# A change to a kernel

A Trainium2 kernel in Tile. Each change is traced through the code before it is run; then its result is given, and at the end why.

## The inputs

From the reference program:

~~~python
D_MODEL = 1024
BATCH = 1
SEQ = 1024
DEPTH = 1
MEM_LEN = 256
HG_HEADS = 4
HG_DK = 128
HG_DV = 128
HG_WIDTH = HG_HEADS * HG_DV
HG_CHUNK = 64
SG_GROUPS = 4
SG_DIM = 128
SG_WIDTH = SG_GROUPS * SG_DIM
SG_CHUNK = 128
MIX_WIDTH = HG_WIDTH + SG_WIDTH
IN_WIDTH = 4 * HG_WIDTH + 2 * SG_WIDTH
X_HEADS = 4
X_HEAD_DIM = D_MODEL // X_HEADS
D_FF = 2816
ALPHA = (2.0 * DEPTH) ** 0.25
BETA = (8.0 * DEPTH) ** -0.25
LN_EPS = 1e-5
kernel_name = "hybrid_hgrn2_sgu_macaron_deepnorm"
_drawn_inputs = setup_inputs
def setup_inputs(seed: int = 0) -> dict:
    key = jax.random.key(seed)
    ks = iter(jax.random.split(key, 48))
    L = DEPTH
    def nrm(shape, scale):
        return jax.random.normal(next(ks), shape, jnp.float32) * scale
    def gain(shape):
        return 1.0 + nrm(shape, 0.05)
    def bias(shape):
        return nrm(shape, 0.01)
    d_in = D_MODEL ** -0.5
    f_in = D_FF ** -0.5
    return {
        "x": nrm((BATCH, SEQ, D_MODEL), 1.0),
        "mem": nrm((BATCH, MEM_LEN, D_MODEL), 1.0),
        "ffn1_w_gate": nrm((L, D_MODEL, D_FF), d_in),
        "ffn1_w_up": nrm((L, D_MODEL, D_FF), d_in),
        "ffn1_w_down": nrm((L, D_FF, D_MODEL), f_in * BETA),
        "ln1_g": gain((L, D_MODEL)),
        "ln1_b": bias((L, D_MODEL)),
        "w_in": nrm((L, D_MODEL, IN_WIDTH), d_in),
        "hg_lb_logits": nrm((DEPTH + 1, HG_HEADS, HG_DK), 0.5),
        "hg_norm_g": gain((L, HG_DV)),
        "sg_ln_g": gain((L, SG_GROUPS, SG_DIM)),
        "sg_ln_b": bias((L, SG_GROUPS, SG_DIM)),
        "sg_w_s": nrm((L, SG_GROUPS, SG_CHUNK, SG_CHUNK), SG_CHUNK ** -0.5),
        "sg_b_s": gain((L, SG_GROUPS, SG_CHUNK)),
        "w_out": nrm((L, MIX_WIDTH, D_MODEL), (MIX_WIDTH ** -0.5) * BETA),
        "ln2_g": gain((L, D_MODEL)),
        "ln2_b": bias((L, D_MODEL)),
        "mem_ln_g": gain((L, D_MODEL)),
        "mem_ln_b": bias((L, D_MODEL)),
        "xa_w_q": nrm((L, D_MODEL, D_MODEL), d_in),
        "xa_w_k": nrm((L, D_MODEL, D_MODEL), d_in),
        "xa_w_v": nrm((L, D_MODEL, D_MODEL), d_in * BETA),
        "xa_w_o": nrm((L, D_MODEL, D_MODEL), d_in * BETA),
        "ln3_g": gain((L, D_MODEL)),
        "ln3_b": bias((L, D_MODEL)),
        "ffn2_w_gate": nrm((L, D_MODEL, D_FF), d_in),
        "ffn2_w_up": nrm((L, D_MODEL, D_FF), d_in),
        "ffn2_w_down": nrm((L, D_FF, D_MODEL), f_in * BETA),
        "ln4_g": gain((L, D_MODEL)),
        "ln4_b": bias((L, D_MODEL)),
    }
def setup_inputs(seed=0):
    import zlib
    import numpy as np
    out = dict(_drawn_inputs(seed))
    spreads = {}
    factors = {'ln1_b': 4.805,
     'hg_norm_g': 5.016,
     'sg_ln_g': 7.085,
     'sg_ln_b': 30.206,
     'sg_b_s': 5.238,
     'ln2_b': 5.637,
     'mem_ln_g': 8.0,
     'mem_ln_b': 41.0,
     'ln3_b': 5.657,
     'ln4_b': 5.86}
    for name, (base, spread) in spreads.items():
        noise = np.random.default_rng([zlib.crc32(name.encode()), seed]).standard_normal(out[name].shape)
        drawn = base * np.exp(spread * noise) if base else spread * noise
        out[name] = __import__('jax').numpy.asarray(drawn.astype(out[name].dtype))
    for name, factor in factors.items():
        out[name] = (out[name] * factor).astype(out[name].dtype)
    return out
~~~

## The kernel

This version passes the check below. Parts that the changes do not touch are left out, as marked.

~~~python
from contextlib import ExitStack
from functools import partial
import concourse.bass as bass
import concourse.tile as tile
from concourse import mybir
from concourse._compat import with_exitstack
F32 = mybir.dt.float32
F32R = mybir.dt.float32r
I32 = mybir.dt.int32
AF = mybir.ActivationFunctionType
ALU = mybir.AluOpType
AX = mybir.AxisListType
P = 128
D = 1024
T = 1024
KT = D // P
NT = T // P
HALF = T // 2
DFF = 2816
NF = DFF // P
MEM = 256
H = 4
CH = 128
ALPHA = 2.0 ** 0.25
EPS = 1e-5
LEVELS = [64, 32, 16, 8, 4, 2, 1]
@with_exitstack
def hybrid_layer_kernel(ctx: ExitStack, tc: tile.TileContext, a, out):
    nc = tc.nc
    PSUM = bass.MemoryType.PSUM
    const = ctx.enter_context(tc.tile_pool(name="const", bufs=1))
    xpool = ctx.enter_context(tc.tile_pool(name="xpool", bufs=1))
    wpool = ctx.enter_context(tc.tile_pool(name="wpool", bufs=5))
    gpool = ctx.enter_context(tc.tile_pool(name="gpool", bufs=22))
    small = ctx.enter_context(tc.tile_pool(name="small", bufs=8))
    psum = ctx.enter_context(tc.tile_pool(name="psum", bufs=1, space=PSUM))
    dram = ctx.enter_context(tc.tile_pool(name="dram", bufs=1, space=bass.MemoryType.DRAM))
    def gt(name, shape=(P, 1024), dtype=F32):
        return gpool.tile(list(shape), dtype, tag="g", name=name)
    def sm(name, shape):
        n = 1
        for d in shape[1:]:
            n *= d
        flat = small.tile([P, 24], F32, tag="sm", name=name)[:, 0:n]
        if len(shape) == 3:
            return flat.rearrange("p (i j) -> p i j", i=shape[1])
        return flat
    def ps_mm(name):
        return psum.tile([P, 512], F32, tag="mm", bufs=8, name=name)
    ps_tr = ps_mm
    flows = []
    def spawn(flow):
        if next(flow, StopIteration) is not StopIteration:
            flows.append(flow)
    def tick():
        flows[:] = [f for f in flows if next(f, StopIteration) is not StopIteration]
    def drain():
        while flows:
            tick()
    ident = const.tile([P, P], F32, name="ident")
    nc.gpsimd.memset(ident, 0.0)
    nc.gpsimd.affine_select(out=ident, in_=ident, compare_op=ALU.not_equal, fill=1.0,
                            base=0, pattern=[[-1, P]], channel_multiplier=1)
    mhalf = const.tile([P, 16], F32, name="mhalf")
    nc.gpsimd.memset(mhalf, -0.5)
    xh = [xpool.tile([P, KT, HALF], F32R, name=f"xh{i}") for i in range(2)]
    xl = [xpool.tile([P, KT, HALF], F32R, name=f"xl{i}") for i in range(2)]
    lops = dram.tile([7, NF // 2, P, HALF], F32, name="lops")
    rops = dram.tile([2, NF // 2, P, HALF], F32, name="rops")
    res = [dram.tile([T, D], F32, name=f"res{i}") for i in range(3)]
    def split(src, hi, lo):
        nc.scalar.activation(hi, src, AF.Copy)
        nc.vector.tensor_tensor(lo, src, hi.bitcast(F32), op=ALU.subtract)
    def load_raw(view, name):
        raw = wpool.tile([P] + list(view.shape[1:]), F32, tag="raw", bufs=3, name=f"{name}_r")
        nc.sync.dma_start(raw, view)
        return raw
    def split_w(raw, name):
        hi = wpool.tile(list(raw.shape), F32R, tag="whi", bufs=6, name=f"{name}_h")
        lo = wpool.tile(list(raw.shape), F32R, tag="wlo", bufs=5, name=f"{name}_l")
        split(raw, hi, lo)
        return hi, lo
    def load_split(view, name):
        return split_w(load_raw(view, name), name)
    def mm3(ps, lh, ll, rh, rl, first, last):
        nc.tensor.matmul(ps, lh, rh, start=first, stop=False)
        nc.tensor.matmul(ps, lh, rl, start=False, stop=False)
        nc.tensor.matmul(ps, ll, rh, start=False, stop=last)
    def wcol(w, c):
        return w[:, c * P:(c + 1) * P].rearrange("(kt p) c -> p kt c", p=P)
    def feat_part(ps, wt, half, t0, n):
        wh, wl = wt
        for k in range(KT):
            mm3(ps[:, t0:t0 + n], wh[:, k, :], wl[:, k, :], xh[half][:, k, t0:t0 + n],
                xl[half][:, k, t0:t0 + n], k == 0, k == KT - 1)
    def feat_group(wt, half, name):
        ps = ps_mm(name)
        feat_part(ps, wt, half, 0, HALF)
        return ps
    def to_xT(h_tile, tt, ks, name, keep=None):
        half, c0 = tt // 4, (tt % 4) * P
        for j in range(0, len(ks), 4):
            pt = ps_tr(f"pt_{name}_{j}")
            for q in range(4):
                nc.tensor.transpose(pt[:, q * P:(q + 1) * P],
                                    h_tile[:, (j + q) * P:(j + q + 1) * P], ident)
            k0 = ks[j]
            ptv = pt.rearrange("p (q t) -> p q t", q=4)
            split(ptv, xh[half][:, k0:k0 + 4, c0:c0 + P], xl[half][:, k0:k0 + 4, c0:c0 + P])
            if keep is not None:
                for i in range(2):
                    key = (k0 // 4, half, i)
                    if key not in keep:
                        keep[key] = gt(f"xf{k0 // 4}{half}{i}_{name}", (P, 2, HALF))
                    nc.scalar.activation(keep[key][:, :, c0:c0 + P], ptv[:, 2 * i:2 * i + 2, :], AF.Copy)
    def rsqrt_eps(dst, src, n, name, scale=None):
        ve = sm(f"ve_{name}", [P, n])
        if scale is None:
            nc.gpsimd.tensor_scalar(ve, src, EPS, None, op0=ALU.add)
        else:
            nc.gpsimd.tensor_scalar(ve, src, scale, EPS, op0=ALU.mult, op1=ALU.add)
        nc.gpsimd.tensor_tensor(dst, ve, mhalf[:, 0:n], op=ALU.pow)
    def load_bc(g, b, name):
        gb = gt(f"g_{name}")
        bb = gt(f"b_{name}")
        nc.sync.dma_start(gb, g.partition_broadcast(P))
        nc.sync.dma_start(bb, b.partition_broadcast(P))
        return gb, bb
    def layer_norm(y, gb, bb, name):
        stt = sm(f"st_{name}", [P, 2, 6])
        for j in range(2):
            nc.vector.bn_stats(stt[:, j, :], y[:, j * 512:(j + 1) * 512])
        mv = sm(f"mv_{name}", [P, 2])
        nc.vector.bn_aggr(mv, stt)
        rs = sm(f"rs_{name}", [P, 1])
        rsqrt_eps(rs, mv[:, 1:2], 1, name)
        nc.vector.scalar_tensor_tensor(y, y, mv[:, 0:1], gb, op0=ALU.subtract, op1=ALU.mult)
        nc.vector.scalar_tensor_tensor(y, y, rs[:, 0:1], bb, op0=ALU.mult, op1=ALU.add)
    def residual_norm(tt, lag, y, res_src, gb, bb, dst, make_xT, name, keep=None):
        r = gt(f"r_{name}")
        nc.sync.dma_start(r, res_src[tt * P:(tt + 1) * P, :])
        if isinstance(y, list):
            for dh in range(2):
                sl = slice(dh * 512, (dh + 1) * 512)
                nc.vector.scalar_tensor_tensor(r[:, sl], r[:, sl], ALPHA, y[dh], op0=ALU.mult, op1=ALU.add)
        else:
            nc.vector.scalar_tensor_tensor(r, r, ALPHA, y, op0=ALU.mult, op1=ALU.add)
        layer_norm(r, gb, bb, name)
        nc.sync.dma_start(dst[tt * P:(tt + 1) * P, :], r)
        if make_xT:
            for _ in range(lag):
                yield
            to_xT(r, tt, list(range(KT)), name, keep)
        yield
    def down_group(w, nk, grp, operand, res_src, gb, bb, dst, make_xT, name, keep=None):
        acc = {tt: [ps_mm(f"acc_{name}_{tt}_{dh}") for dh in range(2)] for tt in grp}
        for k in range(nk):
            wh, wl = load_split(w[k * P:(k + 1) * P, :], f"wd_{name}_{grp[0]}_{k}")
            ops = operand(grp, k)
            for tt in grp:
                oh, ol = ops[tt]
                for dh in range(2):
                    sl = slice(dh * 512, (dh + 1) * 512)
                    mm3(acc[tt][dh], oh, ol, wh[:, sl], wl[:, sl], k == 0, k == nk - 1)
            yield
        for i, tt in enumerate(grp):
            spawn(residual_norm(tt, 2 + i, acc[tt], res_src, gb, bb, dst, make_xT, f"{name}_{tt}", keep))
    def run(flow):
        for _ in flow:
            tick()
    def xT_operand(grp, k):
        return {tt: (xh[tt // 4][:, k, (tt % 4) * P:(tt % 4 + 1) * P],
                     xl[tt // 4][:, k, (tt % 4) * P:(tt % 4 + 1) * P]) for tt in grp}
    def half_sl(hf):
        return slice(hf * HALF, (hf + 1) * HALF)
    def x_combos(xf, name):
        tc_ = {p: [] for p in (4, 5, 6, 7)}
        for j in range(2):
# ... lines 179 to 183 left out
            for p, t in ((6, b22), (5, b11), (7, b12), (4, b21)):
                hi = gt(f"xc{p}h_{name}_{j}", (P, 2, HALF), F32R)
                lo = gt(f"xc{p}l_{name}_{j}", (P, 2, HALF), F32R)
                split(t, hi, lo)
                tc_[p].append((hi, lo))
        def rhs(p, k):
            if p in tc_:
                hi, lo = tc_[p][k // 2]
                return hi[:, k % 2, :], lo[:, k % 2, :]
            hf, kb = {1: (0, 0), 2: (0, 1), 3: (1, 1)}[p]
            return xh[hf][:, kb * 4 + k, :], xl[hf][:, kb * 4 + k, :]
        return rhs
    def w_combos(w, f1, f2, name):
# ... lines 197 to 204 left out
        s4 = wpool.tile([P, KT, P], F32R, tag="whi", bufs=6, name=f"{name}_4")
# ... lines 206 to 211 left out
    def strassen(wc, rhs, name):
# ... lines 213 to 215 left out
        def product(p):
            ps = ps_mm(f"st_{name}_{p}")
            wh, wl = wc[p]
            for k in range(4):
                rh, rl = rhs(p, k)
                mm3(ps, wh[:, k, :], wl[:, k, :], rh, rl, k == 0, k == 3)
            tick()
            return ps
        nc.scalar.activation(b0, product(1), AF.Copy)
        nc.vector.tensor_tensor(t0, b0, product(2), op=ALU.add)
        nc.scalar.activation(t1, product(3), AF.Copy)
        yield top, bot
        nc.scalar.activation(b1, product(5), AF.Copy)
        nc.vector.tensor_tensor(t1, t1, b1, op=ALU.add)
# ... lines 230 to 233 left out
        nc.vector.tensor_tensor(b0, b0, product(4), op=ALU.subtract)
        yield
    def ffn(wg, wu, wd, g, b, res_src, dst, make_xT, xf, name, fetch=None, between=(), before=None):
        wts = {}
        hts = {}
        def weights(f, i):
            if (f, i) not in wts:
                wts[f, i] = load_split(wcol((wg, wu)[i], f), f"w{'gu'[i]}_{name}_{f}")
            return wts[f, i]
        for f, hf in ((0, 0), (1, 0), (0, 1), (1, 1)):
            if (f, hf) == (0, 1):
                drain()
                if before is not None:
                    before()
            if hf == 0:
                hts[f] = gt(f"hb_{name}_{f}", (P, T))
            ps = [None, None]
            parts = 1 if fetch is None or f or hf else 2
            for part in range(parts):
                if fetch is not None and f == 0:
                    fetch(hf, part)
                for i in range(2):
                    if part == 0:
                        ps[i] = ps_mm(f"p{'gu'[i]}_{name}_{f}_{hf}")
                    feat_part(ps[i], weights(f, i), hf, part * HALF // parts, HALF // parts)
                    tick()
            s = hts[f][:, half_sl(hf)]
            nc.scalar.activation(s, ps[0], AF.Silu)
            nc.vector.scalar_tensor_tensor(s, ps[1], 0.5, s, op0=ALU.mult, op1=ALU.mult)
        store_h(0, [hts[i].rearrange("p (h t) -> p h t", h=2) for i in range(2)],
                [gt(f"hs_{name}_{i}", (P, 2, HALF)) for i in range(2)])
        rhs = None
        for i, stage in enumerate(between):
            if i == len(between) - 1:
                rhs = x_combos(xf, name)
            stage()
        rhs = rhs or x_combos(xf, name)
        for f in range(2, NF, 2):
            g2 = strassen(w_combos(wg, f, f + 1, f"wg_{name}_{f}"), rhs, f"g{name}_{f}")
            gts = next(g2)
            if f > 2:
                next(g2)
            u2 = strassen(w_combos(wu, f, f + 1, f"wu_{name}_{f}"), rhs, f"u{name}_{f}")
            uts = next(u2)
            if f == 2:
                next(g2)
            for t in gts:
                nc.scalar.activation(t, t, AF.Silu)
            next(u2)
            for i in range(2):
                nc.vector.scalar_tensor_tensor(gts[i], uts[i], 0.5, gts[i], op0=ALU.mult, op1=ALU.mult)
            store_h(f // 2, gts, uts)
        gb, bb = load_bc(g, b, name)
        down(wd, res_src, gb, bb, dst, make_xT, name)
    SLOT = {1: 0, 5: 1, 6: 2, 2: 3, 4: 4, 7: 5, 3: 6}
    def store_h(kp, h, tmp):
        a11, a21, a12, a22 = h[0][:, 0], h[0][:, 1], h[1][:, 0], h[1][:, 1]
        nc.vector.tensor_tensor(tmp[0][:, 0], a21, a22, op=ALU.add)
        nc.vector.tensor_tensor(tmp[0][:, 1], tmp[0][:, 0], a11, op=ALU.subtract)
        nc.vector.tensor_tensor(tmp[1][:, 0], a11, a21, op=ALU.subtract)
        nc.vector.tensor_tensor(tmp[1][:, 1], a12, tmp[0][:, 1], op=ALU.subtract)
        nc.sync.dma_start(lops[1:3, kp].rearrange("s p t -> p s t"), tmp[0])
        nc.sync.dma_start(lops[5:7, kp].rearrange("s p t -> p s t"), tmp[1])
        nc.sync.dma_start(lops[3:5, kp].rearrange("s p t -> p s t"), h[1])
        nc.sync.dma_start(lops[0, kp], a11)
    def down(wd, res_src, gb, bb, dst, make_xT, name):
# ... lines 300 to 303 left out
        def right(ps, k):
# ... lines 305 to 317 left out
            elif ps == (3, 7):
                r = wpool.tile([P, 2, HALF], F32, tag="raw", bufs=3, name=f"{n}_r")
                for i in range(2):
                    nc.sync.dma_start(r[:, i], wv[1 - i, k][:, HALF:])
                nc.vector.tensor_tensor(r[:, 1], r[:, 0], r[:, 1], op=ALU.subtract)
            else:
                r = load_raw(rops[1, k:min(k + 2, nk)].rearrange("k p d -> p k d"), n)
            return split_w(r, n)
        def left(ps, k):
            s0 = min(SLOT[p] for p in ps)
            src = lops[s0:s0 + 2, k] if len(ps) == 2 else lops[s0, k:min(k + 2, nk)]
            shape = (P, src.shape[0], HALF)
            raw, hi, lo = (gt(f"a{i}_{name}_{ps[0]}_{k}", shape, dt)
                           for i, dt in (("r", F32), ("h", F32R), ("l", F32R)))
            nc.sync.dma_start(raw, src.rearrange("s p t -> p s t"))
            split(raw, hi, lo)
            return hi, lo
        def products(*ps):
            banks = {p: [ps_mm(f"dp_{name}_{p}_{t}") for t in range(4)] for p in ps}
            for k in range(nk):
                i = k % 2 if len(ps) == 1 else 0
                if i == 0:
                    rh, rl = right(ps, k)
                    lh, ll = left(ps, k)
                for j, p in enumerate(ps):
                    r = i if len(ps) == 1 else j
                    l = i if len(ps) == 1 else SLOT[p] - min(SLOT[q] for q in ps)
                    for t in range(4):
                        ts = slice(t * P, (t + 1) * P)
                        mm3(banks[p][t], lh[:, l, ts], ll[:, l, ts], rh[:, r, :], rl[:, r, :],
                            k == 0, k == nk - 1)
                if len(ps) == 2 or i == 1:
                    tick()
            return [banks[p] for p in ps]
        def finish(half, tiles):
            for t in range(4):
                tt = half * 4 + t
                spawn(residual_norm(tt, 2 + t, tiles[t].rearrange("p h d -> p (h d)"), res_src, gb, bb,
                                    dst, make_xT, f"{name}_{tt}"))
        p1, p5 = products(1, 5)
        for t in range(4):
            nc.scalar.activation(top[t][:, 0], p1[t], AF.Copy)
        for t in range(4):
            nc.scalar.activation(bot[t][:, 1], p5[t], AF.Copy)
# ... lines 362 to 379 left out
    kv_dram = [dram.tile([2, P, 1024], F32, name=f"kv{i}") for i in range(2)]
    mT = {}
    def mem_norm():
        gb, bb = load_bc(a["mem_ln_g"][0], a["mem_ln_b"][0], "mem")
        mT["h"] = [gt(f"mTh{j}", (P, 4, MEM), F32R) for j in range(2)]
        mT["l"] = [gt(f"mTl{j}", (P, 4, MEM), F32R) for j in range(2)]
        ms = []
        for mt in range(2):
            m = gt(f"mem{mt}")
            nc.sync.dma_start(m, a["mem"][0, mt * P:(mt + 1) * P, :])
            layer_norm(m, gb, bb, f"mem{mt}")
            ms.append(m)
        yield
        yield
        for mt, m in enumerate(ms):
            for j in range(2):
                pt = ps_tr(f"ptm{mt}_{j}")
                for q in range(4):
                    nc.tensor.transpose(pt[:, q * P:(q + 1) * P],
                                        m[:, (j * 4 + q) * P:(j * 4 + q + 1) * P], ident)
                split(pt.rearrange("p (q t) -> p q t", q=4), mT["h"][j][:, :, mt * P:(mt + 1) * P],
                      mT["l"][j][:, :, mt * P:(mt + 1) * P])
    def mem_keys():
        for c in range(KT):
            wh, wl = load_split(wcol(a["xa_w_k"][0], c), f"wk{c}")
            ps = ps_mm(f"psk{c}")
            for k in range(KT):
                mm3(ps[:, :MEM], wh[:, k, :], wl[:, k, :], mT["h"][k // 4][:, k % 4, :],
                    mT["l"][k // 4][:, k % 4, :], k == 0, k == KT - 1)
            if c % 4 == 0:
                kt = gt(f"k{c}", (P, 4, MEM))
            nc.scalar.activation(kt[:, c % 4, :], ps[:, :MEM], AF.Copy)
            if c % 4 == 3:
                nc.sync.dma_start(kv_dram[0][c // 4], kt.rearrange("p c m -> p (c m)"))
            tick()
    def mem_values():
        acc = [[ps_mm(f"psv{m}_{dh}") for dh in range(2)] for m in range(2)]
        for k in range(KT):
            wh, wl = load_split(a["xa_w_v"][0, k * P:(k + 1) * P, :], f"wv{k}")
            for m in range(2):
                for dh in range(2):
                    sl = slice(dh * 512, (dh + 1) * 512)
                    ms = slice(m * P, (m + 1) * P)
                    mm3(acc[m][dh], mT["h"][k // 4][:, k % 4, ms], mT["l"][k // 4][:, k % 4, ms],
                        wh[:, sl], wl[:, sl], k == 0, k == KT - 1)
            tick()
        for m in range(2):
            v = gt(f"v{m}")
            for dh in range(2):
                nc.scalar.activation(v[:, dh * 512:(dh + 1) * 512], acc[m][dh], AF.Copy)
            nc.sync.dma_start(kv_dram[1][m], v)
    x = a["x"][0]
    xf1, xf2 = {}, {}
    xts = {}
    def load_x(tts):
        for tt in tts:
            xts[tt] = gt(f"x_{tt}")
            nc.sync.dma_start(xts[tt], x[tt * P:(tt + 1) * P, :])
    def fetch_x(hf, part):
        if hf == 1:
            return
        if part == 0:
            load_x((0, 1))
        else:
            load_x((2, 3, 4, 5, 6, 7))
            for tt in range(4, NT):
                spawn(late_x(xts[tt], tt))
        for tt in (0, 1) if part == 0 else (2, 3):
            to_xT(xts[tt], tt, list(range(KT)), f"x{tt}", xf1)
    def late_x(xt, tt):
        for _ in range(tt - 3):
            yield
        to_xT(xt, tt, list(range(KT)), f"x{tt}", xf1)
    def start_mem():
        spawn(mem_norm())
    ffn(a["ffn1_w_gate"][0], a["ffn1_w_up"][0], a["ffn1_w_down"][0],
        a["ln1_g"][0], a["ln1_b"][0], x, res[0], True, xf1, "f1", fetch_x,
        (mem_keys, mem_values), before=start_mem)
    lbt = const.tile([P, H], F32, name="lbt")
    oml = const.tile([P, H], F32, name="oml")
# ... lines 460 to 474 left out
    lbc = const.tile([P, H], F32, name="lbc")
    nc.vector.tensor_scalar(lbc, lbt, 2.0 ** -60, None, op0=ALU.max)
    lmask = const.tile([P, len(LEVELS), 64], F32, name="lmask")
    nc.gpsimd.memset(lmask, 1.0)
    for li, B in enumerate(LEVELS):
        m = lmask[:, li, :].rearrange("p (n r) -> p n r", r=B)
        n = 64 // B
# ... lines 482 to 485 left out
    wsT = const.tile([P, H, P], F32, name="wsT")
# ... lines 487 to 494 left out
    ones = const.tile([P, P], F32, name="ones")
    nc.gpsimd.memset(ones, 1.0)
    sgc = const.tile([P, 2, H], F32, name="sgc")
# ... lines 498 to 503 left out
    sbias = const.tile([P, H, P], F32, name="sbias")
# ... lines 505 to 507 left out
    ngb = const.tile([P, P], F32, name="ngb")
    nc.sync.dma_start(ngb, a["hg_norm_g"][0].partition_broadcast(P))
    w_in = a["w_in"][0]
    state = const.tile([P, H, P], F32, name="state")
    NC2 = NT // 2
    def blk(t, B):
        return t.rearrange("p (n two b) -> p n two b", two=2, b=B)
    def token_units(half, c0, name, evac):
        wts = []
        def unit(i):
            if not wts:
                wts.extend(load_split(w_in[2 * j * P:(2 * j + 2) * P, c0:c0 + 512]
                                      .rearrange("(k p) c -> p k c", p=P), f"{name}{half}{j}")
                           for j in range(KT // 2))
            ps = ps_mm(f"ps_{name}{half}_{i}")
            c = i * P
            for k in range(KT):
                wh, wl = wts[k // 2]
                mm3(ps, xh[half][:, k, c:c + P], xl[half][:, k, c:c + P], wh[:, k % 2, :],
                    wl[:, k % 2, :], k == 0, k == KT - 1)
            evac(i, ps)
        return [partial(unit, i) for i in range(NC2)]
    def feat_unit(half, c, name, evac):
        evac(feat_group(load_split(wcol(w_in, c), f"{name}{half}"), half, f"ps_{name}{half}"))
    class Mixers:
        def __init__(self, half):
            self.half = half
            self.v, self.o, self.u = {}, {}, {}
            self.kq, self.bs = {}, {}
        def pair(self, d, i, n):
            if i // 2 not in d:
                d[i // 2] = gt(f"{n}{self.half}{i // 2}", (P, 2, 512))
            return d[i // 2][:, i % 2, :]
        def evac_iv(self, i, ps):
            nc.scalar.activation(self.pair(self.v, i, "vt"), ps, AF.Copy)
        def evac_f(self, h, ps):
            self.kq[h] = gt(f"kq{self.half}{h}", (P, 2, HALF))
            self.bs[h] = gt(f"bs{self.half}{h}", (P, 2, HALF))
            nc.scalar.activation(self.bs[h][:, 1, :], ps, AF.Sigmoid)
            nc.scalar.activation(self.kq[h][:, 0, :], ps, AF.Sigmoid, scale=-1.0)
        def evac_q(self, h, ps):
            nc.scalar.activation(self.kq[h][:, 1, :], ps, AF.Copy)
        def evac_u(self, g, ps):
            nc.scalar.activation(self.pair(self.u, g, "ut"), ps, AF.Gelu_apprx_tanh)
        def evac_v(self, i, ps):
            spawn(self.spatial_gate(i, ps))
        def evac_g(self, i, ps):
            spawn(self.gate(i, ps))
        def spatial_gate(self, i, ps):
            n = f"{self.half}{i}"
# ... lines 558 to 565 left out
            rs = sm(f"sgrs{n}", [P, 4])
            rsqrt_eps(rs, mv[:, :, 1], 4, f"sg{n}")
            for g in range(4):
                sl = slice(g * P, (g + 1) * P)
                nc.vector.tensor_scalar(va[:, sl], va[:, sl], mv[:, g, 0:1], rs[:, g:g + 1],
                                        op0=ALU.subtract, op1=ALU.mult)
            yield
            yield
            pg = ps_tr(f"psg{n}")
            for g in range(4):
                sl = slice(g * P, (g + 1) * P)
                nc.tensor.matmul(pg[:, sl], va[:, sl], wsT[:, g, :], start=True, stop=True)
            for g in range(4):
                sl = slice(g * P, (g + 1) * P)
                nc.vector.scalar_tensor_tensor(va[:, sl], pg[:, sl], sgc[:, 0, g:g + 1], sbias[:, g, :],
                                               op0=ALU.mult, op1=ALU.add)
            for j in range(2):
                u = self.u[j][:, :, i * P:(i + 1) * P]
                nc.vector.tensor_tensor(u, va[:, j * 256:(j + 1) * 256].rearrange("p (g t) -> p g t", g=2),
                                        u, op=ALU.mult)
        def gate(self, i, ps):
            s = gt(f"sg{self.half}{i}", (P, 512))
            nc.scalar.activation(s, ps, AF.Silu)
            o = self.o[i // 2][:, i % 2, :]
            nc.vector.tensor_tensor(o, o, s, op=ALU.mult)
            yield
            to_xT(o, self.half * NC2 + i, [0, 1, 2, 3], f"oa{self.half}{i}")
            if i == NC2 - 1:
                for j in range(2):
                    ks = slice(4 + 2 * j, 6 + 2 * j)
                    split(self.u[j], xh[self.half][:, ks, :], xl[self.half][:, ks, :])
        def recurrence(self, h):
# ... lines 598 to 600 left out
            nc.scalar.activation(s_h, s_h, AF.Ln, bias=lbc[:, h:h + 1], scale=oml[:, h:h + 1])
            nc.vector.tensor_scalar(kk, kk, oml[:, h:h + 1], None, op0=ALU.mult)
            for c in range(NC2):
                cs = slice(c * CH, (c + 1) * CH)
                nc.vector.tensor_tensor_scan(b[:, cs], ones, s_h[:, cs], 0.0, op0=ALU.mult, op1=ALU.add)
            nc.gpsimd.memset(s_h, 0.0)
            b3 = b.rearrange("p (c t) -> p c t", t=CH)
            yield
            def prep(j):
                e2 = gt(f"e{n}_{j}", (P, 2, HALF))
                for i in range(2):
                    e = e2[:, i, :]
                    if 2 * j + i == len(LEVELS):
                        nc.vector.tensor_tensor(e.rearrange("p (c t) -> p c t", t=CH),
                                                b3[:, :, CH - 1:CH].broadcast_to([P, NC2, CH]), b3,
                                                op=ALU.subtract)
                        continue
                    B = LEVELS[2 * j + i]
                    bv, ev, nb = blk(b, B), blk(e, B), HALF // (2 * B)
                    ref = bv[:, :, 0, B - 1:B].broadcast_to([P, nb, B])
                    nc.vector.tensor_tensor(ev[:, :, 1, :], bv[:, :, 1, :], ref, op=ALU.subtract)
                    if B > 1:
                        nc.vector.tensor_tensor(ev[:, :, 0, :], ref, bv[:, :, 0, :], op=ALU.subtract)
                    else:
                        nc.vector.memset(ev[:, :, 0, :], 0.0)
                nc.scalar.activation(e2, e2, AF.Exp)
                for i in range(2):
                    e = e2[:, i, :]
                    if 2 * j + i == len(LEVELS):
                        nc.vector.tensor_tensor(e, kk, e, op=ALU.mult)
                        continue
                    ev, kv, qv = (blk(t, LEVELS[2 * j + i]) for t in (e, kk, q))
                    nc.vector.tensor_tensor(ev[:, :, 1, :], qv[:, :, 1, :], ev[:, :, 1, :], op=ALU.mult)
                    nc.vector.tensor_tensor(ev[:, :, 0, :], kv[:, :, 0, :], ev[:, :, 0, :], op=ALU.mult)
                return e2
            def score(j, e2):
                psl = ps_mm(f"psl{n}_{j}")
                for i in range(2):
                    li = 2 * j + i
                    if li == len(LEVELS):
                        continue
                    B = LEVELS[li]
                    m = P - B if B >= 16 else P
                    for c in range(NC2):
                        e = e2[:, i, c * CH:(c + 1) * CH]
                        nc.tensor.matmul(psl[:m, (i * NC2 + c) * 64:(i * NC2 + c + 1) * 64]
                                         .rearrange("p (n b) -> p n b", b=B),
                                         e[:, :m], blk(e, B)[:, :, 1, :], start=True, stop=True)
                    nc.vector.copy_predicated(
                        blk(s_h, B)[:m, :, 1, :].rearrange("p (c n) b -> p c n b", c=NC2),
                        lmask[:m, li, :].bitcast(I32).rearrange("p (n b) -> p n b", b=B)
                            .unsqueeze(1).broadcast_to([m, NC2, 64 // B, B]),
                        psl[:m, i * 256:(i + 1) * 256].rearrange("p (c n b) -> p c n b", c=NC2, b=B))
            e0 = prep(0)
            yield
            e1 = prep(1)
            yield
            score(0, e0)
            e2 = prep(2)
            yield
            score(1, e1)
            e3 = prep(3)
            yield
            score(2, e2)
            ebe = sm(f"ebe{n}", [P, NC2])
            nc.scalar.activation(b, b, AF.Exp)
            nc.vector.tensor_copy(ebe.unsqueeze(2), b3[:, :, CH - 1:CH])
            psd = ps_mm(f"psd{n}")
            for c in range(NC2):
                cs = slice(c * CH, (c + 1) * CH)
                nc.tensor.matmul(psd[:, cs], kk[:, cs], q[:, cs], start=True, stop=True)
            nc.vector.tensor_tensor(b, q, b, op=ALU.mult)
            nc.vector.copy_predicated(
                s_h.rearrange("p (c t) -> p c t", c=NC2),
                ident.bitcast(I32).unsqueeze(1).broadcast_to([P, NC2, CH]),
                psd.rearrange("p (c t) -> p c t", c=NC2))
            yield
            score(3, e3)
            ks = gt(f"ks{n}", (P, 2, HALF))
            pt = ps_tr(f"ptk{n}")
            for c in range(NC2):
                cs = slice(c * CH, (c + 1) * CH)
                nc.tensor.transpose(pt[:, cs], e3[:, 1, cs], ident)
            nc.scalar.activation(ks[:, 0, :], pt, AF.Copy)
            yield
            pk = ps_mm(f"pkv{n}")
            for c in range(NC2):
                cs = slice(c * CH, (c + 1) * CH)
                nc.tensor.matmul(pk[:, cs], ks[:, 0, cs], self.v[c // 2][:, c % 2, h * P:(h + 1) * P],
                                 start=True, stop=True)
            before = state[:, h, :] if self.half else None
            if self.half:
                nc.vector.tensor_copy(ks[:, 1, 0:CH], before)
            for c in range(NC2):
                if c == NC2 - 1 and self.half:
                    break
                dst = state[:, h, :] if c == NC2 - 1 else ks[:, 1, (c + 1) * CH:(c + 2) * CH]
                src = pk[:, c * CH:(c + 1) * CH]
                if before is None:
                    nc.vector.tensor_copy(dst, src)
                else:
                    nc.vector.scalar_tensor_tensor(dst, before, ebe[:, c:c + 1], src,
                                                   op0=ALU.mult, op1=ALU.add)
                before = dst
            yield
            po = ps_mm(f"po{n}")
            for c in range(NC2):
                cs = slice(c * CH, (c + 1) * CH)
                first = c == 0 and not self.half
                if not first:
                    nc.tensor.matmul(po[:, cs], b[:, cs], ks[:, 1, cs], start=True, stop=False)
                nc.tensor.matmul(po[:, cs], s_h[:, cs], self.v[c // 2][:, c % 2, h * P:(h + 1) * P],
                                 start=first, stop=True)
            ss = sm(f"ss{n}", [P, NC2])
            for c in range(NC2):
                nc.scalar.activation(ks[:, 0, c * P:(c + 1) * P], po[:, c * P:(c + 1) * P], AF.Square,
                                     accum_out=ss[:, c:c + 1])
            rs = sm(f"hrs{n}", [P, NC2])
            rsqrt_eps(rs, ss, NC2, f"hg{n}", scale=1.0 / P)
            for c in range(NC2):
                nc.vector.scalar_tensor_tensor(self.pair(self.o, c, "ot")[:, h * P:(h + 1) * P],
                                               po[:, c * P:(c + 1) * P], rs[:, c:c + 1], ngb,
                                               op0=ALU.mult, op1=ALU.mult)
        def head(self):
            return token_units(self.half, 1024, "wiv", self.evac_iv) + self.gates(0)
        def gates(self, h):
            return [partial(feat_unit, self.half, 4 + h, f"wf{h}", partial(self.evac_f, h)),
                    partial(feat_unit, self.half, h, f"wq{h}", partial(self.evac_q, h))]
        def us(self, g):
            return [partial(feat_unit, self.half, 16 + g, f"wu{g}", partial(self.evac_u, g))]
        def body(self):
            start = [[partial(spawn_late, self.recurrence, h)] for h in range(H)]
            vs = token_units(self.half, 2560, "wvs", self.evac_v)
            return (start[0] + self.gates(1) + self.us(0) + self.us(1) + start[1] + self.gates(2)
                    + self.us(2) + self.us(3) + start[2] + self.gates(3) + vs[:2] + start[3] + vs[2:])
        def tail(self):
            return token_units(self.half, 1536, "wg", self.evac_g)
    def spawn_late(flow, h):
        spawn(flow(h))
    def play(units):
        for unit in units:
            unit()
            if not (isinstance(unit, partial) and unit.func is spawn_late):
                tick()
    m0, m1 = Mixers(0), Mixers(1)
    play(m0.head())
    play(m0.body())
    play(m1.head())
    play(m0.tail())
    play(m1.body())
    gb, bb = load_bc(a["ln2_g"][0], a["ln2_b"][0], "mx")
    def mix_group(grp):
        return down_group(a["w_out"][0], KT, grp, xT_operand, res[0], gb, bb, res[1], True, "mx")
    run(mix_group((0, 1)))
    play(m1.tail())
# ... lines 756 to 760 left out
    def q_proj(half, c):
        wt = load_split(wcol(a["xa_w_q"][0], c), f"waq{half}_{c}")
        ps = feat_group(wt, half, f"paq{half}_{c}")
        if c % 2 == 0:
            qs[half, c // 2] = (gt(f"aqh{half}_{c}", (P, 2, HALF), F32R),
                                gt(f"aql{half}_{c}", (P, 2, HALF), F32R))
        hi, lo = (t[:, c % 2, :] for t in qs[half, c // 2])
        nc.scalar.activation(hi, ps, AF.Copy, scale=1.0 / 16.0)
        nc.vector.scalar_tensor_tensor(lo, ps, 1.0 / 16.0, hi.bitcast(F32),
                                       op0=ALU.mult, op1=ALU.subtract)
    def scores(half, h):
        qh, ql = qs[half, h]
        for tp in range(2):
            ps = ps_mm(f"pss{half}_{h}_{tp}")
            for i in range(2):
                ts = slice((tp * 2 + i) * P, (tp * 2 + i + 1) * P)
                o = ps[:, i * MEM:(i + 1) * MEM]
                for j in range(2):
                    c = h * 2 + j
                    mm3(o, qh[:, j, ts], ql[:, j, ts], kTh[c // 4][:, c % 4, :],
                        kTl[c // 4][:, c % 4, :], j == 0, j == 1)
            nmx = sm(f"nmx{half}_{h}_{tp}", [P, 2])
            psv = ps.rearrange("p (i m) -> p i m", i=2)
            nc.vector.tensor_reduce(nmx, psv, axis=AX.X, op=ALU.max, negate=True)
            pr = gt(f"pr{half}_{h}_{tp}", (P, 512))
            sums = sm(f"sums{half}_{h}_{tp}", [P, 2])
            for i in range(2):
                nc.scalar.activation(pr[:, i * MEM:(i + 1) * MEM], psv[:, i, :], AF.Exp,
                                     bias=nmx[:, i:i + 1], accum_out=sums[:, i:i + 1])
            nc.vector.reciprocal(sums, sums)
            for i in range(2):
                nc.vector.tensor_scalar(pr[:, i * MEM:(i + 1) * MEM], pr[:, i * MEM:(i + 1) * MEM],
                                        sums[:, i:i + 1], None, op0=ALU.mult)
            prs[half, h, tp] = pr
    pts = {}
    def probs_T(half, h):
        pTh = gt(f"pTh{half}_{h}", (P, 2, HALF), F32R)
        pTl = gt(f"pTl{half}_{h}", (P, 2, HALF), F32R)
        for tp in range(2):
            pr = prs[half, h, tp]
            pt = ps_tr(f"ptp{half}_{h}_{tp}")
            for m in range(2):
                for i in range(2):
# ... lines 804 to 808 left out
    def attend(half, h):
        pTh, pTl = pts[half, h]
        for j in range(2):
            c = h * 2 + j
            cs = slice(c * P, (c + 1) * P)
            ps = ps_mm(f"pao{half}_{c}")
            for m in range(2):
                mm3(ps, vmh[m][:, cs], vml[m][:, cs], pTh[:, m, :], pTl[:, m, :], m == 0, m == 1)
            split(ps, xh[half][:, c, :], xl[half][:, c, :])
    kTh, kTl = ([gt(f"kT{t}{j}", (P, 4, MEM), F32R) for j in range(2)] for t in "hl")
    vmh, vml = ([gt(f"vm{t}{j}", dtype=F32R) for j in range(2)] for t in "hl")
    for j in range(2):
        for i, (hi, lo) in enumerate(((kTh[j].rearrange("p c m -> p (c m)"),
                                       kTl[j].rearrange("p c m -> p (c m)")), (vmh[j], vml[j]))):
            t = gt(f"kv{i}{j}")
            nc.sync.dma_start(t, kv_dram[i][j])
            split(t, hi, lo)
    for c in range(KT):
        q_proj(0, c)
        tick()
    drain()
    scores(0, 0)
    for h in range(H):
        q_proj(1, 2 * h)
        probs_T(0, h)
        if h < H - 1:
# ... lines 835 to 838 left out
        attend(0, h)
    gb, bb = load_bc(a["ln3_g"][0], a["ln3_b"][0], "xa")
    def out_group(grp):
        return down_group(a["xa_w_o"][0], KT, grp, xT_operand, res[1], gb, bb, res[2], True, "xa", xf2)
    first = out_group((0, 1))
    for h in range(H):
        next(first)
        probs_T(1, h)
        if h < H - 1:
            scores(1, h + 1)
        next(first)
        attend(1, h)
    run(first)
# ... lines 852 to 856 left out
_INS = ["x", "mem", "ffn1_w_gate", "ffn1_w_up", "ffn1_w_down", "ln1_g", "ln1_b", "w_in",
# ... lines 858 to 860 left out
def kernel(**inputs):
# ... lines 862 to 868 left out
    for name in _INS:
        arr = _np.ascontiguousarray(inputs[name])
        arrays[f"in_{name}_dram"] = arr
        args[name] = nc.dram_tensor(f"in_{name}_dram", arr.shape, _mybir.dt.from_np(arr.dtype),
                                    kind="ExternalInput").ap()
    out = nc.dram_tensor("out_0_dram", (1, T, D), F32, kind="ExternalOutput").ap()
# ... lines 875 to 879 left out
~~~

## The check

Each version is built for the chip and then run in the instruction-level simulator with its race detector on. The run must end, and the outputs must be finite and agree with the reference within bounds. A version can fail by a data race, a semaphore race, a deadlock, NaN or inf, wrong values, a read of memory that it has not written, or a refusal by the build. The simulator fills memory that was never written with NaN and refuses most reads of bytes that still belong to an earlier tile. Tile gives a tile its slot at its first write; tiles of one tag take their slots in the order in which the code first writes them, while other ready work may be reordered; a deadlock over slots is found when the kernel is built.

## Change 1, to the kernel above

~~~diff
--- before.py
+++ after.py
@@ -46,17 +46,26 @@
             return flat.rearrange("p (i j) -> p i j", i=shape[1])
         return flat
     def ps_mm(name):
-        return psum.tile([P, 512], F32, tag="mm", bufs=8, name=name)
-    ps_tr = ps_mm
+        return psum.tile([P, 512], F32, tag="mm", bufs=6, name=name)
+    def ps_tr(name):
+        return psum.tile([P, 512], F32, tag="tr", bufs=2, name=name)
     flows = []
     def spawn(flow):
-        if next(flow, StopIteration) is not StopIteration:
-            flows.append(flow)
-    def tick():
-        flows[:] = [f for f in flows if next(f, StopIteration) is not StopIteration]
+        wait = next(flow, None)
+        if wait is not None:
+            flows.append([flow, wait])
+    def tick(us):
+        for f in list(flows):
+            f[1] -= us
+            while f[1] <= 0:
+                wait = next(f[0], None)
+                if wait is None:
+                    flows.remove(f)
+                    break
+                f[1] += wait
     def drain():
         while flows:
-            tick()
+            tick(5.0)
     ident = const.tile([P, P], F32, name="ident")
     nc.gpsimd.memset(ident, 0.0)
     nc.gpsimd.affine_select(out=ident, in_=ident, compare_op=ALU.not_equal, fill=1.0,
@@ -148,10 +157,9 @@
         layer_norm(r, gb, bb, name)
         nc.sync.dma_start(dst[tt * P:(tt + 1) * P, :], r)
         if make_xT:
-            for _ in range(lag):
-                yield
+            yield lag
             to_xT(r, tt, list(range(KT)), name, keep)
-        yield
+        yield 0
     def down_group(w, nk, grp, operand, res_src, gb, bb, dst, make_xT, name, keep=None):
         acc = {tt: [ps_mm(f"acc_{name}_{tt}_{dh}") for dh in range(2)] for tt in grp}
         for k in range(nk):
@@ -162,12 +170,12 @@
                 for dh in range(2):
                     sl = slice(dh * 512, (dh + 1) * 512)
                     mm3(acc[tt][dh], oh, ol, wh[:, sl], wl[:, sl], k == 0, k == nk - 1)
-            yield
+            yield 1.3 * len(grp)
         for i, tt in enumerate(grp):
-            spawn(residual_norm(tt, 2 + i, acc[tt], res_src, gb, bb, dst, make_xT, f"{name}_{tt}", keep))
+            spawn(residual_norm(tt, 9 + 6 * i, acc[tt], res_src, gb, bb, dst, make_xT, f"{name}_{tt}", keep))
     def run(flow):
-        for _ in flow:
-            tick()
+        for us in flow:
+            tick(us)
     def xT_operand(grp, k):
         return {tt: (xh[tt // 4][:, k, (tt % 4) * P:(tt % 4 + 1) * P],
                      xl[tt // 4][:, k, (tt % 4) * P:(tt % 4 + 1) * P]) for tt in grp}
@@ -219,7 +227,7 @@
             for k in range(4):
                 rh, rl = rhs(p, k)
                 mm3(ps, wh[:, k, :], wl[:, k, :], rh, rl, k == 0, k == 3)
-            tick()
+            tick(2.6)
             return ps
         nc.scalar.activation(b0, product(1), AF.Copy)
         nc.vector.tensor_tensor(t0, b0, product(2), op=ALU.add)
@@ -256,7 +264,7 @@
                     if part == 0:
                         ps[i] = ps_mm(f"p{'gu'[i]}_{name}_{f}_{hf}")
                     feat_part(ps[i], weights(f, i), hf, part * HALF // parts, HALF // parts)
-                    tick()
+                    tick(5.2 / parts)
             s = hts[f][:, half_sl(hf)]
             nc.scalar.activation(s, ps[0], AF.Silu)
             nc.vector.scalar_tensor_tensor(s, ps[1], 0.5, s, op0=ALU.mult, op1=ALU.mult)
@@ -333,7 +341,8 @@
             split(raw, hi, lo)
             return hi, lo
         def products(*ps):
-            banks = {p: [ps_mm(f"dp_{name}_{p}_{t}") for t in range(4)] for p in ps}
+            banks = {p: [(ps_tr if j and t > 1 else ps_mm)(f"dp_{name}_{p}_{t}") for t in range(4)]
+                     for j, p in enumerate(ps)}
             for k in range(nk):
                 i = k % 2 if len(ps) == 1 else 0
                 if i == 0:
@@ -346,13 +355,12 @@
                         ts = slice(t * P, (t + 1) * P)
                         mm3(banks[p][t], lh[:, l, ts], ll[:, l, ts], rh[:, r, :], rl[:, r, :],
                             k == 0, k == nk - 1)
-                if len(ps) == 2 or i == 1:
-                    tick()
+                tick(2.6 * len(ps))
             return [banks[p] for p in ps]
         def finish(half, tiles):
             for t in range(4):
                 tt = half * 4 + t
-                spawn(residual_norm(tt, 2 + t, tiles[t].rearrange("p h d -> p (h d)"), res_src, gb, bb,
+                spawn(residual_norm(tt, 14 + 6 * t, tiles[t].rearrange("p h d -> p (h d)"), res_src, gb, bb,
                                     dst, make_xT, f"{name}_{tt}"))
         p1, p5 = products(1, 5)
         for t in range(4):
@@ -389,8 +397,7 @@
             nc.sync.dma_start(m, a["mem"][0, mt * P:(mt + 1) * P, :])
             layer_norm(m, gb, bb, f"mem{mt}")
             ms.append(m)
-        yield
-        yield
+        yield 15
         for mt, m in enumerate(ms):
             for j in range(2):
                 pt = ps_tr(f"ptm{mt}_{j}")
@@ -411,7 +418,7 @@
             nc.scalar.activation(kt[:, c % 4, :], ps[:, :MEM], AF.Copy)
             if c % 4 == 3:
                 nc.sync.dma_start(kv_dram[0][c // 4], kt.rearrange("p c m -> p (c m)"))
-            tick()
+            tick(2.6)
     def mem_values():
         acc = [[ps_mm(f"psv{m}_{dh}") for dh in range(2)] for m in range(2)]
         for k in range(KT):
@@ -422,7 +429,7 @@
                     ms = slice(m * P, (m + 1) * P)
                     mm3(acc[m][dh], mT["h"][k // 4][:, k % 4, ms], mT["l"][k // 4][:, k % 4, ms],
                         wh[:, sl], wl[:, sl], k == 0, k == KT - 1)
-            tick()
+            tick(2.6)
         for m in range(2):
             v = gt(f"v{m}")
             for dh in range(2):
@@ -447,8 +454,7 @@
         for tt in (0, 1) if part == 0 else (2, 3):
             to_xT(xts[tt], tt, list(range(KT)), f"x{tt}", xf1)
     def late_x(xt, tt):
-        for _ in range(tt - 3):
-            yield
+        yield 5.2 * (tt - 3)
         to_xT(xt, tt, list(range(KT)), f"x{tt}", xf1)
     def start_mem():
         spawn(mem_norm())
@@ -569,8 +575,7 @@
                 sl = slice(g * P, (g + 1) * P)
                 nc.vector.tensor_scalar(va[:, sl], va[:, sl], mv[:, g, 0:1], rs[:, g:g + 1],
                                         op0=ALU.subtract, op1=ALU.mult)
-            yield
-            yield
+            yield 11
             pg = ps_tr(f"psg{n}")
             for g in range(4):
                 sl = slice(g * P, (g + 1) * P)
@@ -588,7 +593,7 @@
             nc.scalar.activation(s, ps, AF.Silu)
             o = self.o[i // 2][:, i % 2, :]
             nc.vector.tensor_tensor(o, o, s, op=ALU.mult)
-            yield
+            yield 10
             to_xT(o, self.half * NC2 + i, [0, 1, 2, 3], f"oa{self.half}{i}")
             if i == NC2 - 1:
                 for j in range(2):
@@ -605,7 +610,7 @@
                 nc.vector.tensor_tensor_scan(b[:, cs], ones, s_h[:, cs], 0.0, op0=ALU.mult, op1=ALU.add)
             nc.gpsimd.memset(s_h, 0.0)
             b3 = b.rearrange("p (c t) -> p c t", t=CH)
-            yield
+            yield 5.2
             def prep(j):
                 e2 = gt(f"e{n}_{j}", (P, 2, HALF))
                 for i in range(2):
@@ -652,15 +657,15 @@
                             .unsqueeze(1).broadcast_to([m, NC2, 64 // B, B]),
                         psl[:m, i * 256:(i + 1) * 256].rearrange("p (c n b) -> p c n b", c=NC2, b=B))
             e0 = prep(0)
-            yield
+            yield 5.2
             e1 = prep(1)
-            yield
+            yield 5.2
             score(0, e0)
             e2 = prep(2)
-            yield
+            yield 5.2
             score(1, e1)
             e3 = prep(3)
-            yield
+            yield 5.2
             score(2, e2)
             ebe = sm(f"ebe{n}", [P, NC2])
             nc.scalar.activation(b, b, AF.Exp)
@@ -674,7 +679,7 @@
                 s_h.rearrange("p (c t) -> p c t", c=NC2),
                 ident.bitcast(I32).unsqueeze(1).broadcast_to([P, NC2, CH]),
                 psd.rearrange("p (c t) -> p c t", c=NC2))
-            yield
+            yield 5.2
             score(3, e3)
             ks = gt(f"ks{n}", (P, 2, HALF))
             pt = ps_tr(f"ptk{n}")
@@ -682,7 +687,7 @@
                 cs = slice(c * CH, (c + 1) * CH)
                 nc.tensor.transpose(pt[:, cs], e3[:, 1, cs], ident)
             nc.scalar.activation(ks[:, 0, :], pt, AF.Copy)
-            yield
+            yield 5.2
             pk = ps_mm(f"pkv{n}")
             for c in range(NC2):
                 cs = slice(c * CH, (c + 1) * CH)
@@ -702,7 +707,7 @@
                     nc.vector.scalar_tensor_tensor(dst, before, ebe[:, c:c + 1], src,
                                                    op0=ALU.mult, op1=ALU.add)
                 before = dst
-            yield
+            yield 5.2
             po = ps_mm(f"po{n}")
             for c in range(NC2):
                 cs = slice(c * CH, (c + 1) * CH)
@@ -741,7 +746,7 @@
         for unit in units:
             unit()
             if not (isinstance(unit, partial) and unit.func is spawn_late):
-                tick()
+                tick(5.2)
     m0, m1 = Mixers(0), Mixers(1)
     play(m0.head())
     play(m0.body())
@@ -825,7 +830,7 @@
             split(t, hi, lo)
     for c in range(KT):
         q_proj(0, c)
-        tick()
+        tick(5.2)
     drain()
     scores(0, 0)
     for h in range(H):
~~~

### Trace

1. The hunks, in order.
- `ps_mm` drops to `bufs=6`; `ps_tr` becomes its own tag "tr" with `bufs=2`. Each tile is [P, 512] F32, 2 KiB, one bank.
- `spawn`, `tick`, `drain`: a flow now carries a remaining time, and `tick(us)` subtracts from it.
- `residual_norm`: `yield lag`, then `yield 0`. `down_group`: `yield 1.3 * len(grp)`, with lags `9 + 6 * i`. `run` passes the yielded number to `tick`.
- `strassen`: `tick(2.6)`. `ffn`: `tick(5.2 / parts)`.
- `products`: in a pair, tiles t=2,3 of the second product take "tr"; it ticks `2.6 * len(ps)` on every k. `finish`: lags `14 + 6 * t`.
- `mem_norm` 15, `mem_keys` and `mem_values` `tick(2.6)`, `late_x` `5.2 * (tt - 3)`.
- `spatial_gate` 11, `gate` 10, `recurrence` eight times 5.2. `play` and the first `q_proj` loop: `tick(5.2)`.

2. PSUM space: 6 + 2 = 8 tiles of one bank. The Trainium skill's PSUM page gives 8 banks of 2 KiB per partition, so the pool still fits exactly. A pair such as `products(1, 5)` takes 4 + 2 = 6 "mm" and 2 "tr". A "mm" request beyond that would hang, but each list has only those.

3. Can a flow ask for "tr" while a pair holds both? For `products(1, 5)` in the first FFN, `mem_norm` is the candidate. It is spawned by `before()`, and the (0,1) and (1,1) trips tick 5.2 four times. 15 - 3*5.2 = -0.6, so it ends at the third tick, before `mem_keys` reads `mT`. The later calls in `down` are left out and are not guessed at.

4. Scheduler mechanics. Does `yield 0` end a flow wrongly? The test is `wait is None`, and 0 is not None, so the flow is resumed and then removed. With `make_xT` true, after `to_xT` the line `f[1] += wait` adds 0, the while loop continues, `next` gives None and `flows.remove(f)` runs. The strassen generators yield tuples or None but are never spawned. A 5.2 stage under `tick(5.2)` reaches 0 and advances once, with 5.2 restored, so no rounding drift occurs. Under `tick(2.6)` it advances every second tick.

5. `late_x`: the waits for tt=4..7 are 5.2, 10.4, 15.6 and 20.8. `drain()` at (f, hf) == (0, 1) completes all of them before the half-1 matmuls read `xh[1]`. That closes.

6. "mm" pressure while accumulators are held: `mix_group((0, 1))` holds 2*2 = 4 "mm" banks. Recurrence flows then use `psl`, `psd`, `pk` and `po`, each evacuated in its own stage, through the remaining two; `ptk` and `psg` use "tr". Each release comes from a reader written before the next first write needs the slot. `mem_values` also holds four. No slot cycle shows here.

7. Does every recurrence finish before its `gate` reads `self.o`? Its yields are: after `b3`, `e0`, `e1`, `e2`, `e3`, the `psd` copy, the `ks` copy, and the state loop. That is eight; `spawn` runs to the first, so eight further advances are needed, 41.6 in total. The last advance holds the only write of the head's columns: `self.pair(self.o, c, "ot")[:, h * P:(h + 1) * P]`.

8. Half 0, head 3: `body` puts `start[3]` before `vs[2:]`, giving two ticks. `m1.head()` has four token units and two gate units, six ticks. 8*5.2 = 41.6, so `po` is traced at the eighth tick, just before `play(m0.tail())`. That closes, with no margin.

9. Half 1, head 3: `vs[2:]` of `play(m1.body())` gives 10.4, two advances (`e0`, then `e1`). Next comes `run(mix_group((0, 1)))`. With len(grp)=2 each yield is 2.6. It yields once per k, KT = 8 times:
- k=0: 5.2 goes to 2.6, no advance.
- k=1: 0, so `score(0)` and `prep(2)`.
- k=3: `score(1)` and `prep(3)`.
- k=5: `score(2)` and `psd`.
- k=7: `score(3)`, `ptk`, `ks`.

After the last yield `down_group` only spawns the two residual flows and ends. The total is 10.4 + 20.8 = 31.2 against 41.6, so six advances out of eight. The `pk` and `po` stages have not been traced. Before the change the same stretch gave 2 + 8 = 10 advances, which covers the eight.

10. Is there another tick before the tail? The printed sequence is `run(mix_group((0, 1)))` followed directly by `play(m1.tail())`, with no line omitted between. `load_bc`, `load_split` and the spawns contain no tick. The omitted opening of `recurrence` could only add delay if it yielded.

11. `play(m1.tail())`, unit 0: `evac_g` calls `spawn(self.gate(0, ps))`, which immediately runs `o = self.o[i // 2][:, i % 2, :]` and `nc.vector.tensor_tensor(o, o, s, op=ALU.mult)` over all 512 columns. The dictionary entry exists: head 2 had six 5.2 ticks plus 20.8, ten advances, so heads 0 to 2 have written columns 0..383. Columns 384..511 belong to head 3 and no instruction written so far has written them. Could Tile delay the read until head 3's write? The write is traced after the read, so the dependence tracked is write-after-read; the multiply goes first.

12. Unit 0's tick then runs `pk`. Unit 1 spawns `gate(1)`, which reads the same gap in row `i % 2 = 1`, and only then does its tick run `po`. So token tiles 0 and 1 of half 1 are read unwritten, whereas tiles 2 and 3 are complete. The "ot" tile sits in a "g" slot out of 22 that has been reused many times, so those 128 columns are still an earlier tile's bytes or never-written NaN; the read is refused or poisoned at that instruction.

13. Other changed waits near here: `spatial_gate` of half 1, spawned by `vs[3]`, needs 11 and receives 5.2 + 20.8 before the tail, so `self.u` is ready for the final split. Half 1's `va` multiply reads written data. The finish order in the tail of `down` and the mixing groups after `m1.tail()` are left out.

14. Weighing: the PSUM split shows no slot cycle in the printed lines. The head-3 shortfall follows from fixed trace-time arithmetic (31.2 of 41.6) and holds on every schedule. The forecast is that the multiply in `gate(0)` of half 1 reads columns 384..511 of its `ot` tile before any write, and the run stops on that read rather than merely producing NaN at the output.

Verdict before the run: it reads memory that it has not written, or goes out of bounds (chance of passing: 3 in 100).

### Result

The version read memory that it had not written, or went out of bounds.

~~~text
RuntimeError: Attempt to read data for sbuf tensor ot10_7698 (id: 889) accessed memory that's potentially conflicting with
  - ut00_5913 (line 39, id: 714)
~~~

## Trying a fix

Steps 9 to 12 found this fault: ot10_7698 (id: 889) is half 1's first `pair(self.o, ..., "ot")` tile, read by `gate(0)` before head 3 wrote columns 384..511; its slot still belongs there to ut00_5913 (id: 714). Head 3 must finish before `m1.tail()`, whatever its waits sum to.

~~~diff
--- before.py
+++ after.py
@@ -758,4 +758,5 @@
         return down_group(a["w_out"][0], KT, grp, xT_operand, res[0], gb, bb, res[1], True, "mx")
     run(mix_group((0, 1)))
+    drain()
     play(m1.tail())
     run(mix_group((2, 3)))
~~~

`drain()` traces head 3's `pk` and `po` stages before any half 1 `gate`, so all 512 columns are written first. It also finishes the two residual flows, whose transposes replace only columns of `xh[0]` that the first mixing group has read. No tile is added, and the banks in use stay at 6 plus 2. The remaining risk is a shortened wait around the left-out lines of `down` or the later mixing groups. Chance of passing: 84 in 100.

The patched version passed the check.

The pass bears out the order of head 3 before the gates; no chip ran the patched version. `drain()` cures the fault but over-orders: the residual flows also lose their waits of 9 and 15 under the tail units. "Only columns of `xh[0]`" is false: `to_xT` also writes `xl[0]`. "Before `m1.tail()`" is stricter than needed; the bound is `gate(0)`'s multiply. Moving `start[3]` before `vs[:2]` instead would give head 3 of half 1 exactly 41.6; that was not run. In the patched version head 3 of half 0 still has no margin.

## Why change 1 failed

The deciding rule is from the code and from how Tile tracks dependences: a generator's read is ordered by where it is traced, so a write traced later cannot feed it. The old `run` ticked once per yield: 2 + 8 = 10 advances protected the same line.

A chip would be harmed (not run): at unit 1's tick head 3 is traced before `gate(0)`'s `to_xT` and overwrites those columns, so they enter the transpose without the gate factor.

The trace in hindsight. Steps 9 to 11 decided it, and they hold. Step 12 left open whether the read would be refused or poisoned; the result settles that it was refused. The message does not say which gate read first, since token tiles 0 and 1 share one tile; likely it was `gate(0)`, whose multiply is traced first. Steps 3 and 13 leave parts of `down` and the groups after `m1.tail()` unseen; the verdict does not rest on them, and the patched version passed with them unchanged. Step 13's finding that `self.u` was ready holds: 5.2 + 20.8 = 26 against 11.

To carry over. When flows that were advanced once per unit are advanced by time instead, add up for each flow the time that all the ticks traced between its spawn and the first reader of its result give, and compare it with the sum of the flow's waits, above all where a caller ticks by less than the flow's step.
